# A change to a kernel

A Trainium2 kernel in Tile for eight cores. Each change is traced through the code before it is run; then its result is given, and at the end why.

## The inputs

From the reference program:

~~~python
D_MODEL = 2048
BATCH = 1
SEQ = 128
DEPTH = 1
DEC_BATCH = 1
DEC_SEQ = 512
PAST_LEN = 256
GRID_W = 64
N_HEADS_A = 8
HEAD_K = 128
HEAD_V = 128
WIDTH_A = N_HEADS_A * HEAD_V
N_GROUPS_B = 8
GROUP_C = 128
WIDTH_B = N_GROUPS_B * GROUP_C
MIX_WIDTH = WIDTH_A + WIDTH_B
SGU_CHUNK = 128
DELTA_CHUNK = 64
SHORT_CONV = 5
FFN_CONV = 3
D_FF = 5632
N_MOD = 6
EPS = 1e-6
QK_WIDTH = N_HEADS_A * HEAD_K
QKV_WIDTH = 2 * QK_WIDTH + WIDTH_A
IN_OFFSETS = (QKV_WIDTH, QKV_WIDTH + WIDTH_A, QKV_WIDTH + WIDTH_A + 2 * N_HEADS_A,
              QKV_WIDTH + WIDTH_A + 4 * N_HEADS_A, QKV_WIDTH + WIDTH_A + 4 * N_HEADS_A + WIDTH_B)
P_IN = QKV_WIDTH + WIDTH_A + 4 * N_HEADS_A + 2 * WIDTH_B
kernel_name = "hybrid_gdn_gmlp_flow_step"
_first_inputs = setup_float32
_narrow_inputs = setup_float32
~~~

The reference program's inputs, by name, type and shape, before any split over the cores:

~~~text
x_prompt: bfloat16 [1, 128, 2048]
x_sample: bfloat16 [1, 512, 2048]
state_fwd: bfloat16 [1, 1, 8, 128, 128]
state_bwd: bfloat16 [1, 1, 8, 128, 128]
c: bfloat16 [1, 2048]
c_ctx: bfloat16 [2048]
w_ada: bfloat16 [1, 2048, 12288]
b_ada: bfloat16 [1, 12288]
norm1_w: bfloat16 [1, 2048]
w_in: bfloat16 [1, 2048, 6176]
conv_a_w: bfloat16 [1, 1, 5, 3072]
a_log: bfloat16 [1, 2, 8]
dt_bias: bfloat16 [1, 2, 8]
gdn_norm_w: bfloat16 [1, 128]
sgu_norm_w: bfloat16 [1, 1024]
sgu_w: bfloat16 [1, 8, 128, 128]
sgu_b: bfloat16 [1, 8, 128]
w_out: bfloat16 [1, 2048, 2048]
norm2_w: bfloat16 [1, 2048]
w_up: bfloat16 [1, 2048, 11264]
ffn_conv_w: bfloat16 [1, 3, 3, 11264]
ffn_conv_b: bfloat16 [1, 11264]
w_down: bfloat16 [1, 5632, 2048]
final_norm_w: bfloat16 [2048]
~~~

## The kernel

This version passes the check below. Parts that the changes do not touch are left out, as marked.

~~~python
from collections import deque
import ml_dtypes
import numpy as np
import concourse.bass as bass
from concourse import mybir
F32 = mybir.dt.float32
BF = mybir.dt.bfloat16
A = mybir.AluOpType
AF = mybir.ActivationFunctionType
AX = mybir.AxisListType.X
SP = {mybir.EngineType.SP}
ALLC = ("core_a", "core_b", "hbm")
GROUPS = [list(range(8))]
D = 2048
KT = 16
EPS = 1e-6
FF = 704
LEVELS = (1, 2, 4, 8, 16, 32, 64)
def input_shard_spec():
    return {
        "c": (None, ALLC),
        "c_ctx": (ALLC,),
# ... lines 23 to 31 left out
        "norm2_w": (None, ALLC),
        "final_norm_w": (ALLC,),
    }
def _consts():
    n = np.arange(128)
    p, f = n[:, None], n[None, :]
    ident = (p == f).astype(np.float32)
    cum = np.stack([(p <= f), (p >= f)], 1).astype(np.float32)
    big = np.float32(1e30)
    neg = np.stack(
        [
            np.where(f >= p, 0, -big),
            np.where(f < p, 0, big),
            np.where(f <= p, 0, -big),
            np.where(f > p, 0, big),
        ],
        1,
    ).astype(np.float32)
    mk = []
    for m in LEVELS:
        full = (p // (2 * m) == f // (2 * m)) & ((p // m) % 2 == 0) & ((f // m) % 2 == 1)
        odd = full.reshape(128, 64 // m, 2, m)[:, :, 1].reshape(128, 64)
        fullb = (p // (2 * m) == f // (2 * m)) & ((p // m) % 2 == 1) & ((f // m) % 2 == 0)
        even = fullb.reshape(128, 64 // m, 2, m)[:, :, 0].reshape(128, 64)
        mk.append(np.stack([odd, even], 1) * -1.0)
    mk = np.stack(mk, 1).astype(np.float32)
    ca = np.concatenate([ident, np.ones((128, 128), np.float32)], 1)
    cb = np.concatenate([cum.reshape(128, -1), neg.reshape(128, -1), mk.reshape(128, -1)], 1)
    return ca.astype(ml_dtypes.bfloat16), cb.astype(ml_dtypes.bfloat16)
def kernel(tc, ins, outs):
    nc = tc.nc
    te, ve, se, po, sy = nc.tensor, nc.vector, nc.scalar, nc.gpsimd, nc.sync
    def exchange(out, src, stream=None, **pat):
        with tc.collective(replica_groups=GROUPS, shared_outs=[out], sems=1, stream=stream) as cc:
            (recv,) = cc.sems
            inc = cc.remote_dma_broadcast_einops(out, src, remote_sem=recv, **pat)
            cc.wait_inc(recv, inc, acquire=[out])
    def gather(out, src, pattern="R p f -> S p R f", stream=None):
        exchange(out, src, stream, repeat=pattern)
    def alltoall(out, src, pattern="R p S f -> S p R f", stream=None):
        exchange(out, src, stream, rearrange=pattern)
    pid = nc.partition_id()
    ca_np, cb_np = _consts()
    ca_d = nc.inline_tensor(ca_np, name="csta")
    cb_d = nc.inline_tensor(cb_np, name="cstb")
    per_cm = tc.sbuf_pool(name="per", bufs=1)
    per = per_cm.__enter__()
    bg_cm = tc.sbuf_pool(name="bg", bufs=1, side="right")
    bg = bg_cm.__enter__()
    ps_cm = tc.psum_pool(name="ps", bufs=4)
    psp = ps_cm.__enter__()
    def at(kb, shape, dt, name, bufs=1):
        return bg.tile(shape, dt, name=name, offset=int(kb * 1024), bufs=bufs)
    def bank(tag="f", dt=F32):
        return psp.tile([128, 512 if dt == F32 else 1024], dt, name="ps_" + tag, tag=tag)
    ca = per.tile([128, 256], BF, name="ca")
    sy.dma_start(out=ca[:], in_=ca_d[:, :])
    ident, ones = ca[:, 0:128], ca[:, 128:256]
    stA, stB, stC, stD = (per.tile([128, 128], BF, name="st" + n) for n in "ABCD")
    for st_ in (stB, stA, stD, stC):
        ve.memset(st_[:], 0.0)
    def rows(ap):
        return ap.rearrange("(a p) -> a p", p=128)
    se.dma_start(out=stB[0:2, :], in_=rows(ins["c_ctx"][:]))
    se.dma_start(out=stB[2:4, :], in_=rows(ins["c"][0, :]))
    se.dma_start(out=stA[0:96, :], in_=rows(ins["b_ada"][0, :]))
    se.dma_start(out=stA[96:112, :], in_=rows(ins["norm1_w"][0, :]))
    se.dma_start(out=stA[112:114, :], in_=rows(ins["norm2_w"][0, :]))
    se.dma_start(out=stA[114:116, :], in_=rows(ins["final_norm_w"][:]))
    ada_src = ins["w_ada"][0].rearrange("(k p) n -> p k n", p=128)
    w_in = ins["w_in"][0].rearrange("(t p) n -> p t n", p=128)
    ada1 = at(20, [128, 2, 4096], BF, "ada1")
    m1 = at(20, [128, 64], F32, "m1")
    xt = [at(36 + 4 * i, [128, D], BF, f"x{i}") for i in range(5)]
    wab = per.tile([128, KT, 32], BF, name="wab")
    NCB = 256 + 512 + 7 * 128
    cb = per.tile([128, NCB], BF, name="cb")
    cum = cb[:, 0:256].rearrange("p (d i) -> p d i", d=2)
    negm = cb[:, 256:768]
    zmask = cb[:, 768:NCB].rearrange("p (l i) -> p l i", l=7)
    adb = per.tile([128, 2, 2], BF, name="adb")
    wq = at(20, [128, 3, KT, 128], BF, "wq")
    wt = at(36, [128, 2, KT, 128], BF, "wt")
    wu = at(32, [128, KT, 128], BF, "wu")
    st0 = per.tile([128, 2, 128], BF, name="st0")
    sguw = per.tile([128, 128], BF, name="sguw")
    sgub = per.tile([1, 128], BF, name="sgub")
    snw = per.tile([128, 128], BF, name="snw")
    xo = per.tile([128, 5, 256], BF, name="xo")
    ada2 = [at(56 + 8 * q, [128, 2, 2048], BF, f"ada2_{q}") for q in range(4)]
    wo = at(100, [128, KT, 256], BF, "wo")
    def load_x(i):
        sy.dma_start(out=xt[i][:], in_=ins["x_prompt"][0] if i == 0 else ins["x_sample"][0, (i - 1) * 128 : i * 128, :])
    def load_w(dst, col):
        sy.dma_start(out=dst, in_=w_in[:, :, bass.ds(col + pid * 128, 128)])
    mhalf = per.tile([128, 1], F32, name="mhalf")
    po.memset(mhalf[:], -0.5)
    epst = per.tile([128, 1], F32, name="epst")
    po.memset(epst[:], EPS)
    def rsqrt(out, src):
        return po.tensor_tensor(out, src, mhalf[0 : out.shape[0], :].to_broadcast([out.shape[0], out.shape[-1]]), op=A.pow)
    def rsqrt_act(out, src, scale):
        return se.activation(out, src, AF.Abs_reciprocal_sqrt, scale=scale, bias=epst[0 : out.shape[0], :])
    with tc.manual_schedule(engines=SP):
        for i in range(4):
            load_x(i)
        for h in range(2):
            sy.dma_start(out=ada1[:, :, h * 2048 : h * 2048 + 2048], in_=ada_src[:, :, h * 2048 : h * 2048 + 2048])
        load_x(4)
    pB = bank("f", BF)
    te.transpose(pB[:, 0:128], stB[:], ident)
    csil = per.tile([128, 2, 2], BF, name="csil")
    se.activation(csil[:].rearrange("p k v -> p v k"), pB[:, 0:4].rearrange("p (v k) -> p v k", v=2), AF.Silu)
    pA = bank("f", BF)
    te.transpose(pA[:, 0:128], stA[:], ident)
    colA = per.tile([128, 128], F32, name="colA")
    mods = per.tile([128, 96, 2], F32, name="mods")
    def ada_mm(wtile, lo, n, pm):
        for t in range(n):
            for k in range(2):
                te.matmul(
                    pm[:, (lo + t) * 2 : (lo + t) * 2 + 2],
                    lhsT=wtile[:, k, t * 128 : (t + 1) * 128],
                    rhs=csil[:, k, :],
                    start=k == 0,
                    stop=k == 1,
                )
    def mod_sum(lo, n, rec):
        o = mods[:, lo : lo + n].rearrange("p t v -> p (t v)")
        ve.tensor_reduce(o, rec.rearrange("p r f -> p f r"), axis=AX, op=A.add)
        ve.tensor_tensor(
            mods[:, lo : lo + n],
            mods[:, lo : lo + n],
            colA[:, lo : lo + n].unsqueeze(2).to_broadcast([128, n, 2]),
            op=A.add,
        )
    ssx = per.tile([128, 6], F32, name="ssx")
    rsx = per.tile([128, 6], F32, name="rsx")
    hT = at(0, [128, KT, 640], BF, "hT")
    hflat = hT[:].rearrange("p k t -> p (k t)")
    def ss_act(i, a, b, c):
        se.activation(hflat[:, i * D + a : i * D + b], xt[i][:, a:b], AF.Square, accum_out=ssx[:, c : c + 1])
    def ss_dve(i, a, b, c):
        ve.scalar_tensor_tensor(
            hflat[:, i * D + a : i * D + b], xt[i][:, a:b], 1.0, xt[i][:, a:b], A.mult, A.mult, accum_out=ssx[:, c : c + 1]
        )
    def rstd_x(i):
        ve.tensor_scalar(rsx[:, i : i + 1], ssx[:, i : i + 1], 1.0 / D, EPS, A.mult, A.add)
        rsqrt(rsx[:, i : i + 1], rsx[:, i : i + 1])
    def scale_x(i):
        ve.tensor_scalar(xt[i][:], xt[i][:], rsx[:, i : i + 1], None, A.mult)
    first = per.tile([1, 1], BF, name="first")
    first_f = per.tile([1, 1], F32, name="first_f")
    a1 = per.tile([128, 16, 2], F32, name="a1")
    mr1 = at(88, [128, 8, 64], F32, "mr1")
    pm = bank("f")
    ada_mm(ada1, 0, 32, pm)
    with tc.manual_schedule(engines={mybir.EngineType.DVE, mybir.EngineType.Activation}):
        ve.tensor_copy(first[:], ca[0:1, bass.ds(pid, 1)])
        ss_act(0, 0, D, 0)
        ss_dve(1, 0, D, 1)
        rstd_x(0)
        scale_x(0)
        rstd_x(1)
        ve.tensor_copy(colA[:], pA[:, 0:128])
        ss_act(2, 0, D, 2)
        ss_dve(3, 0, D, 3)
        scale_x(1)
        rstd_x(2)
        rstd_x(3)
        scale_x(2)
        scale_x(3)
        ve.tensor_copy(m1[:], pm[:, 0:64])
        ss_act(4, 0, 1024, 4)
        ss_dve(4, 1024, D, 5)
        ve.tensor_tensor(ssx[:, 4:5], ssx[:, 4:5], ssx[:, 5:6], op=A.add)
        rstd_x(4)
        scale_x(4)
        gather(mr1[:], m1[:])
        mod_sum(0, 32, mr1[:])
        ve.scalar_tensor_tensor(
            a1[:], mods[:, 16:32], 1.0, colA[:, 96:112].unsqueeze(2).to_broadcast([128, 16, 2]), A.add, A.mult
        )
    with tc.manual_schedule(engines=SP):
        load_w(wq[:, 1], 1024)
        sy.dma_start(out=wab[:], in_=w_in[:, :, 4096:4128])
        sy.dma_start(out=cb[:], in_=cb_d[:, :])
        sy.dma_start(out=adb[:, 0, :], in_=ins["a_log"][0].rearrange("d h -> (d h)").partition_broadcast(128))
        sy.dma_start(out=adb[:, 1, :], in_=ins["dt_bias"][0].rearrange("d h -> (d h)").partition_broadcast(128))
        for q in (1, 0, 2):
            sy.dma_start(
                out=stD[5 * q : 5 * q + 5, :], in_=ins["conv_a_w"][0, 0, :, bass.ds(q * 1024 + pid * 128, 128)]
            )
        sy.dma_start(out=stD[15:16, :], in_=ins["gdn_norm_w"][:, :])
        load_w(wq[:, 0], 0)
        load_w(wq[:, 2], 2048)
        for q in range(4):
            sy.dma_start(out=ada2[q][:], in_=ada_src[:, :, 4096 + q * 2048 : 6144 + q * 2048])
        fcw = ins["ffn_conv_w"][0].rearrange("a b n -> (a b) n")
        for h in range(2):
            base = h * 5632
            for t in range(9):
                sy.dma_start(
                    out=stC[h * 45 + t * 5 : h * 45 + t * 5 + 5, :], in_=rows(fcw[t, bass.ds(base + pid * FF, 640)])
                )
            sy.dma_start(out=stC[90:99, h * 64 : h * 64 + 64], in_=fcw[:, bass.ds(base + 640 + pid * FF, 64)])
            sy.dma_start(
                out=stC[99 + 5 * h : 104 + 5 * h, :], in_=rows(ins["ffn_conv_b"][0, bass.ds(base + pid * FF, 640)])
            )
            sy.dma_start(
                out=stC[109:110, h * 64 : h * 64 + 64], in_=ins["ffn_conv_b"][:, bass.ds(base + 640 + pid * FF, 64)]
            )
        load_w(wt[:, 0], 4128 + 1024)
        sy.dma_start(out=snw[:], in_=ins["sgu_norm_w"][0].partition_broadcast(128))
        sy.dma_start(out=sguw[:], in_=ins["sgu_w"][0, 0])
        sy.dma_start(out=sgub[:], in_=ins["sgu_b"][0])
        load_w(wt[:, 1], 3072)
        load_w(wu[:], 4128)
        sy.dma_start(out=st0[:, 0, :], in_=ins["state_fwd"][0, 0, 0])
        sy.dma_start(out=st0[:, 1, :], in_=ins["state_bwd"][0, 0, 0])
        sy.dma_start(
            out=wo[:], in_=ins["w_out"][0].rearrange("(t p) n -> p t n", p=128)[:, :, bass.ds(pid * 256, 256)]
        )
        sy.dma_start(out=xo[:, 0, :], in_=ins["x_prompt"][0, :, bass.ds(pid * 256, 256)])
        sy.dma_start(
            out=xo[:, 1:5, :],
            in_=ins["x_sample"][0].rearrange("(c p) n -> p c n", p=128)[:, :, bass.ds(pid * 256, 256)],
        )
    for t in range(KT):
        pt = bank("fg"[t % 2], BF)
        for i in range(5):
            te.transpose(pt[:, i * 128 : (i + 1) * 128], xt[i][:, t * 128 : (t + 1) * 128], ident)
        for v, lo, hi in ((0, 0, 128), (1, 128, 640)):
            if t % 5 in (1, 3):
                se.activation(
                    hT[:, t, lo:hi], pt[:, lo:hi], AF.Identity, scale=a1[:, t, v : v + 1], bias=mods[:, t, v : v + 1]
                )
            else:
                ve.tensor_scalar(
                    hT[:, t, lo:hi], pt[:, lo:hi], a1[:, t, v : v + 1], mods[:, t, v : v + 1], A.mult, A.add
                )
    CH = (0, 1, 4, 2, 3)
    GR = ((0, 1), (1, 3), (3, 5))
    xpad = at(136, [128, 3, 648], BF, "xpad")
    po.memset(xpad[:, :, 0:2], 0.0)
    po.memset(xpad[:, :, 130:134], 0.0)
    po.memset(xpad[:, :, 646:648], 0.0)
    ZT = []
    for g, (lo, hi) in enumerate(GR):
        n = hi - lo
        zall = at(108 + 4 * lo, [128, 2048 * n], BF, f"zt{g}")
        po.memset(zall[:], 0.0)
        zz = []
        o = 0
        for m in LEVELS:
            w_ = 2 * n * (128 + m)
            zz.append(zall[:, o : o + w_].rearrange("p (q f) -> p q f", q=2 * n))
            o += w_
        ZT.append(zz)
    XX = at(47.5, [128, 5, 2, 256], BF, "XX")
    po.tensor_copy(
        XX[:].rearrange("p c d (s f) -> p (c d s) f", s=2), ident.unsqueeze(1).to_broadcast([128, 20, 128])
    )
    def small(name, dt=F32, shape=(128, 5, 2)):
        return per.tile(list(shape), dt, name=name)
    zm = per.tile([128, 7, 2, 128], BF, name="zm")
    wabs = per.tile([128, KT, 4], BF, name="wabs")
    abt = per.tile([128, 5, 4], F32, name="abt")
    spt, sneg, srel, glog, beta, ebe, lnb = (
        small(n) for n in ("spt", "sneg", "srel", "glog", "beta", "ebe", "lnb")
    )
    ealog = small("ealog", shape=(128, 2))
    ghl = small("ghl", BF, (128, 2, 5, 2))
    gc, ngc, kdx, egl, egc, beg = (small(n) for n in ("gc", "ngc", "kdx", "egl", "egc", "beg"))
    E = per.tile([128, 5, 4, 128], BF, name="E")
    colB = per.tile([128, 16], F32, name="colB")
    gnw = per.tile([128, 1], F32, name="gnw")
    dconv = at(139.875, [128, 15, 128], BF, "dconv")
    kq = at(146.5, [128, 5, 256], BF, "kq")
    kn = at(128, [128, 5, 128], BF, "kn")
    qn = at(129.25, [128, 5, 128], BF, "qn")
    vb = at(130.5, [128, 5, 2, 128], BF, "vb")
    kbg = at(133, [128, 5, 2, 128], BF, "kbg")
    kqT = at(52.5, [128, 5, 256], BF, "kqT")
    vv = at(151.5, [128, 5, 128], BF, "vv")
    ssq, rqk = small("ssq"), small("rqk")
    ja = per.tile([128, 128], BF, name="ja")
    jk = per.tile([128, 128], BF, name="jk")
    colC = per.tile([128, 110], F32, name="colC")
    i32 = per.tile([128, 32], BF, name="i32")
    m2 = per.tile([128, 128], F32, name="m2")
    mo = per.tile([128, 4, 2, 2], F32, name="mo")
    a2 = per.tile([128, 2, 2], F32, name="a2")
    sg = per.tile([128, 5, 128], BF, name="sg")
    gsv = at(149, [128, 5, 128], BF, "gsv")
    uT = at(150.25, [128, 640], BF, "uT")
    sst = per.tile([128, 5], F32, name="sst")
    rsv = per.tile([128, 5], F32, name="rsv")
    ssr = per.tile([128, 8, 5], F32, name="ssr")
    swT = per.tile([128, 128], BF, name="swT")
    obT = per.tile([128, 640], BF, name="obT")
    svn = at(152.75, [128, 5, 128], BF, "svn")
    idf = per.tile([128, 128], F32, name="idf")
    sso = per.tile([128, 5], F32, name="sso")
    rso = per.tile([128, 5], F32, name="rso")
    oaS = [per.tile([128, n], BF, name=f"oaS{q}") for q, n in enumerate((128, 256, 256))]
    og = per.tile([128, 5, 128], BF, name="og")
    Sb = per.tile([128, 2, 4, 128], BF, name="Sb")
    sto = per.tile([128, 2, 128], BF, name="sto")
    xoT = at(42.25, [128, 2, 640], BF, "xoT")
    nth = [0]
    def scratch():
        nth[0] += 1
        return at(44 + nth[0] % 3, [128, 256], F32, f"th{nth[0]}")
    def silu2(dst, src, n):
        for a in range(0, n, 256):
            b = min(n, a + 256)
            th = scratch()
            se.activation(th[:, 0 : b - a], src[:, a:b], AF.Tanh, scale=0.5)
            ve.scalar_tensor_tensor(dst[:, a:b], th[:, 0 : b - a], 1.0, src[:, a:b], A.add, A.mult)
    fills = deque()
    def fill(n):
        while n > 0 and fills:
            fills.popleft()()
            n -= 1
    def fill_project(w, evac_s, evac_p):
        box = {}
        def sample(k):
            if k == 0:
                box["s"] = bank("f")
            for kk in (k, k + 1):
                te.matmul(
                    box["s"][:], lhsT=w[:, kk, :], rhs=hT[:, kk, 128:640], start=kk == 0, stop=kk == KT - 1
                )
            if k == KT - 2:
                evac_s(box["s"][:])
        def prompt(k):
            if k == 0:
                box["p"] = bank("f")
            for kk in range(k, k + 8):
                te.matmul(
                    box["p"][:, 0:128], lhsT=w[:, kk, :], rhs=hT[:, kk, 0:128], start=kk == 0, stop=kk == KT - 1
                )
            if k == KT - 8:
                evac_p(box["p"][:, 0:128])
        p_ = [lambda k=k: prompt(k) for k in range(0, KT, 8)]
        s_ = [lambda k=k: sample(k) for k in range(0, KT, 2)]
        return p_, s_
    def fill_tokmajor(w, evac):
        box = {}
        def piece(i, k):
# ... lines 383 to 392 left out
            if k == 8 and i == 0:
                evac(slice(0, 1), p[:, 0:128])
        return [[lambda i=i, k=k: piece(i, k) for i in c for k in (0, 8)] for c in ((0,), (1, 2, 3, 4))]
    def conv_in(j):
        p_, s_ = fill_project(
            wq[:, j],
            lambda p: se.copy(xpad[:, j, 134:646], p),
            lambda p: ve.tensor_copy(xpad[:, j, 2:130], p),
        )
        fills.extend(p_ + s_)
    def conv5(dst, i, j):
        off = 0 if i == 0 else 132 + (i - 1) * 128
        for s in range(5):
            te.matmul(
                dst, lhsT=xpad[:, j, off + s : off + s + 128], rhs=dconv[:, j * 5 + s, :], start=s == 0, stop=s == 4
            )
    def cols(ap, m, par):
        return ap.rearrange("p (b t m) -> p b t m", t=2, m=m)[:, :, par, :]
    def cols2(ap, m, par):
        return ap.rearrange("p d (b t m) -> p d b t m", t=2, m=m)[:, :, :, par, :]
    def compact(ap, m):
        return ap.rearrange("p d (b m) -> p d b m", m=m)
    def ATt(i, d):
        return E[:, i, 2 * d, :]
    def XT(i, d):
        return XX[:, CH.index(i), d, (1 - d) * 128 : (1 - d) * 128 + 128]
    ET = mybir.EngineType
    ordered = tc.manual_schedule(engines={ET.PE, ET.DVE, ET.Activation, ET.Pool})
    ordered.__enter__()
    ve.tensor_copy(
        wabs[:], wab[:].rearrange("p k (q h) -> p k q h", h=8)[:, :, :, bass.ds(pid, 1)].rearrange("p k q h -> p k (q h)")
    )
    ve.tensor_copy(zm[:], zmask.unsqueeze(2).to_broadcast([128, 7, 2, 128]))
# ... lines 426 to 437 left out
    pB2 = bank("g", BF)
    te.transpose(pB2[:, 0:128], stD[:], ident)
    ve.tensor_copy(abt[:].rearrange("p c q -> p (c q)"), pab[:, 0:20])
    ve.tensor_tensor(spt[:], abt[:, :, 0:2], adb[:, 1, :].unsqueeze(1).to_broadcast([128, 5, 2]), op=A.add)
# ... lines 442 to 455 left out
    ve.tensor_tensor(
        dconv[:],
        ident.unsqueeze(1).to_broadcast([128, 15, 128]),
        colB[:, 0:15].unsqueeze(2).to_broadcast([128, 15, 128]),
        op=A.mult,
# ... lines 461 to 481 left out
    def conv_kq(c):
        i = CH[c]
        pc = bank("g")
        conv5(pc[:, 0:128], i, 0)
        conv5(pc[:, 128:256], i, 1)
        silu2(kq[:, i, :], pc, 256)
    def decays(c):
        i = CH[c]
        pE = bank("f")
        te.matmul(pE[:], lhsT=ident, rhs=negm, start=True, stop=False)
        for d in range(2):
            for h in range(2):
# ... lines 494 to 509 left out
    def norm_a(g):
        lo, hi = GR[g]
        for c in range(lo, hi):
            i = CH[c]
            se.activation(ja[:], kq[:, i, 0:128], AF.Square, accum_out=ssq[:, c, 0:1])
            ve.scalar_tensor_tensor(
                jk[:], kq[:, i, 128:256], 1.0, kq[:, i, 128:256], A.mult, A.mult, accum_out=ssq[:, c, 1:2]
            )
        rg = rqk[:, lo:hi].rearrange("p c a -> p (c a)")
        ve.tensor_scalar(rg, ssq[:, lo:hi].rearrange("p c a -> p (c a)"), 4.0 * EPS, None, A.add)
        return rsqrt(rg, rg)
    def norm_b(g):
        for c in range(*GR[g]):
            i = CH[c]
            ve.tensor_scalar(kn[:, i, :], kq[:, i, 128:256], rqk[:, c, 1:2], None, A.mult)
            ve.tensor_scalar(qn[:, i, :], kq[:, i, 0:128], rqk[:, c, 0:1], 128.0**-0.5, A.mult, A.mult)
            pT = bank("g", BF)
            te.transpose(pT[:, 0:128], qn[:, i, :], ident)
            te.transpose(pT[:, 128:256], kn[:, i, :], ident)
            se.copy(kqT[:, i, :], pT[:, 0:256])
    def norm_c(g):
        for c in range(*GR[g]):
            i = CH[c]
            pG = bank("g")
            te.matmul(pG[:, 0:256], lhsT=kqT[:, i, 128:256], rhs=kqT[:, i, :], start=True, stop=True)
            Ei = E[:, i].rearrange("p (d f) t -> p d (f t)", f=2)
            ve.tensor_tensor(Ei, pG[:, 0:256].unsqueeze(1).to_broadcast([128, 2, 256]), Ei, op=A.mult)
    def conv_v(cs):
        p = bank("f")
        for n, i in enumerate(cs):
            conv5(p[:, n * 128 : (n + 1) * 128], i, 2)
        silu2(vv[:, cs[0] : cs[-1] + 1].rearrange("p c e -> p (c e)"), p, 128 * len(cs))
    box2 = {}
    def ada_piece(q, h):
        if q == 0 and h == 0:
            box2["pm"] = bank("f")
        for t in range(8 * h, 8 * h + 8):
            for k in range(2):
                o = (q * 16 + t) * 2
                te.matmul(
                    box2["pm"][:, o : o + 2],
                    lhsT=ada2[q][:, k, t * 128 : (t + 1) * 128],
                    rhs=csil[:, k, :],
                    start=k == 0,
                    stop=k == 1,
                )
        if q == 3 and h == 1:
            ve.tensor_copy(m2[:], box2["pm"][:, 0:128])
    fills.extend([lambda q=q, h=h: ada_piece(q, h) for q in range(4) for h in range(2)])
    kdec = at(136, [128, 5, 2, 128], BF, "kdec")
    qdec = at(138.5, [128, 5, 2, 128], BF, "qdec")
    qdT = at(141, [128, 5, 2, 128], BF, "qdT")
    nwT = at(143.5, [128, 5, 2, 128], BF, "nwT")
    def kbgs(g):
        for c in range(*GR[g]):
            for d in range(2):
                i = CH[c]
                po.tensor_scalar(kbg[:, i, d, :], kn[:, i, :], beg[:, i, d : d + 1], 0.0, A.mult, A.add)
    wup = {}
    def operands(c):
        i = CH[c]
        for d in range(2):
            po.tensor_scalar(vb[:, i, d, :], vv[:, i, :], beta[:, i, d : d + 1], 0.0, A.mult, A.add)
            po.tensor_scalar(kdec[:, i, d, :], kn[:, i, :], kdx[:, i, d : d + 1], 0.0, A.mult, A.add)
            if i:
                po.tensor_scalar(qdec[:, i, d, :], qn[:, i, :], egc[:, i, d : d + 1], 0.0, A.mult, A.add)
    def modulation():
        box2["mr2"] = at(20, [128, 8, 128], F32, "mr2")
        gather(box2["mr2"][:], m2[:])
        wup_src = ins["w_up"][0].rearrange("(t p) n -> p t n", p=128)
        for j in (3, 0, 1, 2):
            w_ = wup[j] = at(56 + 11 * j, [128, 4, 1408], BF, f"wup{j}")
            for o, c, n in ((0, 0, FF), (768, 5632, 640), (FF, 6272, 64)):
                sy.dma_start(
                    out=w_[:, :, o : o + n], in_=wup_src[:, 4 * j : 4 * j + 4, bass.ds(c + pid * FF, n)]
                )
    def ffn_conv_cols():
        pC_ = bank("g", BF)
        te.transpose(pC_[:, 0:128], stC[:], ident)
        ve.tensor_copy(colC[:], pC_[:, 0:110])
        for q in range(4):
            ve.tensor_copy(i32[32 * q : 32 * q + 32, :], ident[32 * q : 32 * q + 32, 32 * q : 32 * q + 32])
    fills.append(modulation)
    conv_in(2)
    fills.extend([lambda: conv_v((0,)), lambda: conv_v((1, 2)), lambda: conv_v((3, 4))])
    def evac_g(sl, p):
        n = (sl.stop - sl.start) * 128
        silu2(sg[:, sl].rearrange("p c e -> p (c e)"), p, n)
    def evac_sv(sl, p):
        se.activation(gsv[:, sl].rearrange("p c e -> p (c e)"), p, AF.Gelu_apprx_tanh)
        for i in range(sl.start, sl.stop):
            se.activation(ja[:], gsv[:, i, :], AF.Square, accum_out=sst[:, i : i + 1])
    def after_sv():
        gather(ssr[:], sst[:], stream="s")
    for part_ in fill_tokmajor(wt[:, 0], evac_sv):
        fills.extend(part_)
    fills.append(after_sv)
    g_p, g_s = fill_tokmajor(wt[:, 1], evac_g)
    u_p, u_s = fill_project(
        wu,
        lambda p: se.activation(uT[:, 128:640], p, AF.Gelu_apprx_tanh),
        lambda p: se.activation(uT[:, 0:128], p, AF.Gelu_apprx_tanh),
    )
    fills.extend(g_p + u_p)
    fills.append(ffn_conv_cols)
    n_late = len(g_s + u_s)
    fills.extend(g_s + u_s)
    def merge_a(li, m, g):
        lo, hi = GR[g]
        nq = 2 * (hi - lo)
        z = ZT[g][li]
        p1 = bank("g")
        for c in range(lo, hi):
            for d in range(2):
                par = 1 - d
                q = 2 * (c - lo) + d
                te.matmul(
                    p1[:, q * 64 : q * 64 + 64],
                    lhsT=E[:, CH[c], 2 * d + 1, :],
                    rhs=cols(XX[:, c, d, par * 128 : par * 128 + 128], m, par),
                    start=True,
                    stop=True,
                )
        ve.tensor_tensor(
            cols2(z[:, :, m : m + 128], m, 0),
            compact(p1[:, 0 : nq * 64].rearrange("p (q t) -> p q t", t=64), m),
            compact(zm[:, li].rearrange("p c (d t) -> p (c d) t", d=2)[:, 0:nq], m),
            op=A.mult,
        )
        return p1
    def merge_b(li, m, g, p1):
        lo, hi = GR[g]
        nq = 2 * (hi - lo)
        z = ZT[g][li]
        last = m == 64
        for c in range(lo, hi):
            q = 2 * (c - lo)
            zf, zb = z[:, q, 0:128], z[:, q + 1, m : m + 128]
# ... lines 648 to 655 left out
        if last:
            for s, d in ((1, 0), (0, 1)):
                xv = XX[:, lo:hi, d, s * 192 : s * 192 + 64]
                ve.tensor_tensor(xv, xv, pv_[:, s, 0 : hi - lo, d, :], op=A.add)
            return
        XS = XX[:, lo:hi].rearrange("p c d (s f) -> p (c d) s f", s=2)
        for s in range(2):
# ... lines 663 to 669 left out
    def sgu_a():
        ve.tensor_reduce(rsv[:], ssr[:].rearrange("p r f -> p f r"), axis=AX, op=A.add)
        ve.tensor_scalar(rsv[:], rsv[:], 1.0 / 1024, EPS, A.mult, A.add)
        rsqrt(rsv[:], rsv[:])
        pw_ = bank("f", BF)
        te.transpose(pw_[:, 0:128], sguw[:], ident)
        ve.tensor_copy(swT[:], pw_[:, 0:128])
    def sgu_b(ch):
        pmx = bank("f")
        n = len(ch) * 128
        c0 = ch[0] * 128
        for q, i in enumerate(ch):
            ve.scalar_tensor_tensor(svn[:, i, :], gsv[:, i, :], rsv[:, i : i + 1], snw[:], A.mult, A.mult)
            o = pmx[:, q * 128 : q * 128 + 128]
            te.matmul(o, lhsT=svn[:, i, :], rhs=swT[:], start=True, stop=False)
            te.matmul(o, lhsT=ones[0:1, :], rhs=sgub[:], start=False, stop=True)
        ve.tensor_tensor(obT[:, c0 : c0 + n], pmx[:, 0:n], uT[:, c0 : c0 + n], op=A.mult)
# ... lines 687 to 689 left out
    SETS = ((0, 128, 0), (128, 256, 1), (384, 256, 1))
    def out_mm(chunks, lo):
        po_ = bank("g")
        for c, i in enumerate(chunks):
# ... lines 694 to 703 left out
            se.activation(ja[:], o, AF.Square, accum_out=sso[:, lo + c : lo + c + 1])
        return po_
    def out_gate(po_, chunks, lo):
        for c, i in enumerate(chunks):
            ve.scalar_tensor_tensor(
                og[:, lo + c, :], po_[:, c * 128 : (c + 1) * 128], rso[:, lo + c : lo + c + 1], sg[:, i, :], A.mult, A.mult
            )
    def out_a(chunks, lo):
        po_ = out_mm(chunks, lo)
        hi = lo + len(chunks)
        rsqrt_act(rso[:, lo:hi], sso[:, lo:hi], 1.0 / 128)
        out_gate(po_, chunks, lo)
    def out_b(chunks, lo, dst):
        pto = bank("g", BF)
        for c, i in enumerate(chunks):
            te.transpose(pto[:, c * 128 : (c + 1) * 128], og[:, lo + c, :], ident)
        ve.tensor_scalar(dst, pto[:, 0 : len(chunks) * 128], gnw[:], None, A.mult)
    stream = ("a", "b", "a")
    oaG = {}
    obg = {}
    xm = [per.tile([128, 2, n], BF, name=f"xm{q}") for q, n in enumerate((130, 256, 256))]
    rsB, h2, sqs, wbanks, ssgs = {}, {}, {}, {}, {}
    def ob_part(si):
        N = SETS[si][1]
        for t in range(2):
            pb = wbanks[si, t] = bank("f")
            for r in range(8):
                te.matmul(
                    pb[:, 0:N], lhsT=wo[:, 8 + r, t * 128 : (t + 1) * 128], rhs=obg[si][:, r], start=r == 0, stop=False
                )
    def oa_part(si):
# ... lines 735 to 738 left out
                te.matmul(
                    pb[:, 0:N], lhsT=wo[:, r, t * 128 : (t + 1) * 128], rhs=oaG[si][:, r, :], start=False, stop=r == 7
                )
            xc = x1[:, t, c0 : c0 + N]
            ve.scalar_tensor_tensor(xc, pb[:, 0:N], mo[:, 0, t, v : v + 1], xoT[:, t, c0 : c0 + N], A.mult, A.add)
            if t == 0:
                se.mul(xm[si][:, t, 0:N], xc, a2[:, t, v : v + 1])
            else:
                ve.tensor_scalar(xm[si][:, t, 0:N], xc, a2[:, t, v : v + 1], None, A.mult)
        M = N + 2 if si == 0 else N
        h2[si] = at((154, 116.25, 108)[si], [128, 8, 2, M], BF, f"h2_{si}")
        gather(
            h2[si][:].rearrange("p r t f -> p r (t f)"),
            xm[si][:].rearrange("p t f -> p (t f)"),
            stream=("b", "a", "b")[si],
        )
        sqs[si] = at((148.5, 146.5, 147.5)[si], [128, 2, N], BF, f"sq{si}")
        se.activation(sqs[si][:], x1[:, :, c0 : c0 + N], AF.Square)
    def rstd_gather(si):
        nt = SETS[si][1] // 128
        pss = bank("g")
        for c in range(nt):
            for t in range(2):
                te.matmul(
                    pss[:, c : c + 1],
                    lhsT=sqs[si][:, t, c * 128 : (c + 1) * 128],
                    rhs=ones[:, 0:1],
                    start=t == 0,
                    stop=t == 1,
                )
        ssl = per.tile([128, nt], F32, name=f"ssl{si}")
        se.copy(ssl[:], pss[:, 0:nt])
        ssgs[si] = per.tile([128, 8, nt], F32, name=f"ssg{si}")
        gather(ssgs[si][:], ssl[:], stream=("s", "s", None)[si])
    def rstd_bcast(si):
        nt = SETS[si][1] // 128
        rsl = per.tile([128, nt], F32, name=f"rsl{si}")
        ve.tensor_reduce(rsl[:], ssgs[si][:].rearrange("p r f -> p f r"), axis=AX, op=A.add)
        rsqrt_act(rsl[:], rsl[:], 1.0 / D)
        pbc = bank("g")
        for c in range(nt):
            te.matmul(
                pbc[:, c * 128 : (c + 1) * 128],
                lhsT=rsl[:, c : c + 1].to_broadcast([128, 128]),
                rhs=idf[:],
                start=True,
                stop=True,
            )
        rsB[si] = at((34.5, 52.5, 53.5)[si], [128, nt * 128], F32, f"rsB{si}")
        ve.tensor_copy(rsB[si][:], pbc[:, 0 : nt * 128])
    biasC = per.tile([128, 11, 2], F32, name="biasC")
    padsP = at(158.25, [128, 11, 130], BF, "padsP")
    pd = {}
    def pgrid(ct):
        return pd["s"][:, ct, :].rearrange("p (r f) -> p r f", r=10)
    ORDER = (4, 9, 10, 0, 1, 2, 3, 5, 6, 7, 8)
    cnt = [0]
    def wcols(k, ct):
        o = ct * 128 if ct < 5 else 640 if ct == 10 else 768 + (ct - 5) * 128
        return wup[k // 4][:, k % 4, o : o + 128]
    def up(si, ct):
        N = SETS[si][1]
        M = N + 2 if si == 0 else N
        ps_ = bank("f" if ct % 2 else "g")
        for k in range(KT):
            te.matmul(
                ps_[:, 0:M], lhsT=wcols(k, ct), rhs=h2[si][:, k // 2, k % 2, :], start=k == 0, stop=k == KT - 1
            )
        cnt[0] += 1
        if si == 0:
            ve.tensor_copy(biasC[:, ct, :], ps_[:, 128:130])
            ts = at(169.25 + 0.5 * (cnt[0] % 4), [128, 128], F32, f"ts{cnt[0]}")
        else:
            ts = at(100 + cnt[0] % 4, [128, 256], F32, f"ts{cnt[0]}")
        ins_ = ve.tensor_tensor(ts[:], ps_[:, 0:N], rsB[si][:], op=A.mult)
        if si == 0:
            se.activation(padsP[:, ct, 1:129], ts[:], AF.Identity, bias=biasC[:, ct, 0:1])
        else:
            se.activation(
                pgrid(ct)[:, 4 * si - 3 : 4 * si + 1, 1:65],
                ts[:].rearrange("p (r f) -> p r f", r=4),
                AF.Identity,
                bias=biasC[:, ct, 1:2],
            )
        return ins_.ins
    dgp = at(24, [128, 11, 9, 32], BF, "dgp")
    pfills = deque()
    def pfill(n):
        while n > 0 and pfills:
            pfills.popleft()()
            n -= 1
    def diag(ct):
        if ct < 10:
            w_ = colC[:, 0:90].rearrange("p (h t c) -> p h t c", h=2, c=5)[:, ct // 5, :, ct % 5]
        else:
            w_ = colC[:, 90:99]
        po.tensor_tensor(
            dgp[:, ct],
            i32[:].unsqueeze(1).to_broadcast([128, 9, 32]),
            w_.unsqueeze(2).to_broadcast([128, 9, 32]),
            op=A.mult,
        )
    pfills.extend([lambda ct=ct: diag(ct) for ct in range(11)])
    def bcol(blocks, name):
        b = per.tile([128, 4], F32, name=name)
        def row(i):
            for cg, ct in blocks[i]:
                po.tensor_copy(
                    b[32 * cg : 32 * cg + 32, i : i + 1], colC[32 * i : 32 * i + 32, 99 + ct : 100 + ct]
                )
        pfills.extend([lambda i=i: row(i) for i in range(4)])
        return b
    TAIL = (
        ((0, 4), (1, 10), (2, 9)),
        ((0, 4), (1, 10), (2, 9)),
        ((0, 4), (2, 9), (3, 10)),
        ((0, 4), (2, 9), (3, 10)),
    )
    GATE = tuple(tuple((j, j) for j in range(4)) for _ in range(4))
    VAL = tuple(tuple((j, 5 + j) for j in range(4)) for _ in range(4))
    bT, bG, bV = bcol(TAIL, "bT"), bcol(GATE, "bG"), bcol(VAL, "bV")
    po.memset(padsP[:, :, 0:1], 0.0)
    po.memset(padsP[:, :, 129:130], 0.0)
    held = deque()
    def slot(g, li, n=0):
        p1 = merge_a(li, LEVELS[li], g)
        flush()
        held.append((li, LEVELS[li], g, p1))
        fill(n)
    def flush():
        while held:
            merge_b(*held.popleft())
    conv_kq(0)
    norm_a(0)
    conv_kq(1)
    conv_kq(2)
    norm_a(1)
    conv_kq(3)
    conv_kq(4)
    norm_b(0)
    decays(0)
    norm_a(2)
    fill(1)
    norm_c(0)
    decays(1)
    norm_b(1)
    slot(0, 0, 1)
    decays(2)
    flush()
    fill(1)
    kbgs(1)
    norm_b(2)
    norm_c(1)
    slot(0, 1)
    decays(3)
    fill(1)
    flush()
    kbgs(2)
    decays(4)
    norm_c(2)
    slot(0, 2, 2)
    for n, (g, li) in enumerate(
        ((1, 0), (2, 0), (0, 3), (1, 1), (2, 1), (0, 4), (1, 2), (2, 2), (0, 5), (1, 3), (2, 3), (0, 6), (1, 4))
    ):
        slot(g, li, 2 if n < 3 else 3)
        if 5 <= n <= 9:
            operands(n - 5)
        if n == 10:
            own = bass.ds(pid * 2, 2)
            ve.tensor_reduce(
                mo[:].rearrange("p m t v -> p m (t v)"),
                box2["mr2"][:].rearrange("p r (m f) -> p m f r", m=4)[:, :, bass.ds(pid * 4, 4), :],
                axis=AX,
                op=A.add,
# ... lines 913 to 945 left out
    for i in CH[1:]:
        pQ = bank("g", BF)
        for d in range(2):
            te.transpose(pQ[:, d * 128 : d * 128 + 128], qdec[:, i, d, :], ident)
        se.copy(qdT[:, i].rearrange("p d t -> p (d t)"), pQ[:, 0:256])
    slot(1, 6, 2)
# ... lines 952 to 954 left out
    for t in range(2):
        px = bank("f", BF)
        for i in range(5):
            te.transpose(px[:, i * 128 : (i + 1) * 128], xo[:, i, t * 128 : (t + 1) * 128], ident)
        ve.tensor_copy(xoT[:, t, :], px[:, 0:640])
    ve.tensor_copy(idf[:], ident)
    for i in CH[1:]:
        pw = bank("g")
# ... lines 963 to 1023 left out
    pfill(4)
    for ct in ORDER[1:5]:
        up(0, ct)
    ob_part(1)
    oa_part(1)
# ... lines 1029 to 1035 left out
    pfill(99)
    for ct in ORDER[8:]:
        up(0, ct)
    ordered.__exit__(None, None, None)
    str_ = at(149, [128, 8, 256], BF, "str")
    gather(str_[:], sto[:].rearrange("p d e -> p (d e)"), stream="s")
    for d in range(2):
        sy.dma_start(out=outs[2 + d][0, 0].rearrange("h k e -> k h e"), in_=str_[:, :, d * 128 : d * 128 + 128])
    wdn = at(0, [128, 6, D], BF, "wdn")
    wd = ins["w_down"][0]
    def load_wdn(after):
        def load(k, p, n, row):
            x = sy.dma_start(out=wdn[p : p + n, k, :], in_=wd[row : row + n, :])
            tc.add_manual_dep(
                x.ins,
                after.name,
                mybir.DependencyInfo(mybir.DependencyClass.Sync, mybir.DependencyReason.DATA),
                reason="behind the exchanges",
            )
# ... lines 1055 to 1061 left out
    CS = ((0, 128), (128, 192), (320, 320))
    actT = at(45, [128, 6, 640], BF, "actT")
    def conv(blocks, si):
        pcs = [bank("f") for _ in range(4)]
        order = [(i, cg, ct) for i in range(4) for cg, ct in blocks[i]]
        r0, nr = ((1, 0), (0, 3), (3, 5))[si]
        for tap in range(9) if si else range(3, 6):
            dy, dx = tap // 3, tap % 3
            for i, cg, ct in order:
                r = slice(32 * i, 32 * i + 32)
                te.matmul(
                    pcs[i][32 * cg : 32 * cg + 32, 0 : CS[si][1]],
                    lhsT=dgp[r, ct, tap, :],
                    rhs=pgrid(ct)[r, r0 + dy : r0 + dy + nr, dx : dx + 64] if si else padsP[r, ct, dx : dx + 128],
                    start=tap == (0 if si else 3),
                    stop=tap == (8 if si else 5),
                    tile_position=(32 * i, 32 * cg),
                    skip_group_check=True,
                )
        return pcs
    gts = {}
    def conv_tail(si):
        c0, N = CS[si]
        pcs = conv(TAIL, si)
        base = (165.25, 116.25, 119.25)[si]
        u_ = N / 512
        gtl = at(base + 4 * u_, [128, 2, N], BF, f"gtl{si}")
        gt5 = [at(base + (6 + q) * u_, [128, N], BF, f"gt5{si}_{q}") for q in range(2)]
        c = slice(c0, c0 + N)
        for i in range(4):
# ... lines 1092 to 1108 left out
    def conv_gate(si):
        c0, N = CS[si]
        gts[si] = at((165.25, 116.25, 119.25)[si], [128, 4, N], BF, f"gts{si}")
        pcs = conv(GATE, si)
        for i in range(4):
            se.activation(gts[si][:, i, :], pcs[i][:, 0:N], AF.Silu, bias=bG[:, i : i + 1])
    def conv_val(si):
        c0, N = CS[si]
        pcs = conv(VAL, si)
        for i in range(4):
            ve.scalar_tensor_tensor(
                actT[:, i, c0 : c0 + N], pcs[i][:, 0:N], bV[:, i : i + 1], gts[si][:, i, :], A.add, A.mult
            )
    KORD = (4, 5, 0, 1, 2, 3)
    DOWN = (
# ... lines 1124 to 1153 left out
    def finish_a(g):
# ... lines 1155 to 1164 left out
        for t in range(2):
            pr = bank("fg"[t])
            for r in range(8):
                te.matmul(
                    pr[:, 0:N], lhsT=ident, rhs=rec[:, r, t * N : t * N + N], start=r == 0, stop=r == 7
                )
            ve.scalar_tensor_tensor(
# ... lines 1172 to 1177 left out
        for q, (o, n) in enumerate(tiles):
            py = bank("f", BF)
            for t in range(2):
                te.transpose(py[0:n, t * 128 : t * 128 + 128], xf[:, t, o : o + n], ident)
            for t in range(2):
                te.matmul(
# ... lines 1184 to 1190 left out
    def finish_b(g):
# ... lines 1192 to 1194 left out
        rsy = per.tile([128, nt], F32, name=f"rsy{g}")
# ... lines 1196 to 1198 left out
        for q, (o, n) in enumerate(tiles):
# ... lines 1200 to 1202 left out
            dst = outs[1][0, c0 + o - 128 : c0 + o - 128 + n, :] if c0 else outs[0][0]
            sy.dma_start(out=dst, in_=yo[0:n].rearrange("p r f -> p (r f)"))
    rstd_bcast(1)
    for n, ct in enumerate(ORDER):
        x_ = up(1, ct)
        if n == 0:
            load_wdn(x_)
# ... lines 1210 to 1215 left out
    rstd_bcast(2)
    for n, ct in enumerate(ORDER):
        up(2, ct)
        if n == 1:
            conv_tail(1)
# ... lines 1221 to 1250 left out
~~~

## The check

Each version is built for the chip and then run in the instruction-level simulator with its race detector on. The run must end, and the outputs must be finite and agree with the reference within bounds. A version can fail by a data race, a semaphore race, a deadlock, NaN or inf, wrong values, a read of memory that it has not written, or a refusal by the build. The simulator fills memory that was never written with NaN and refuses most reads of bytes that still belong to an earlier tile. Tile gives a tile its slot at its first write; tiles of one tag take their slots in the order in which the code first writes them, while other ready work may be reordered; a deadlock over slots is found when the kernel is built. The race detector takes semaphore waits and drains, with what follows from them, as order. Queue order serves between TensorE's matmuls and transposes, except in the row-tile case below; on another engine it does not order a compute instruction's write after an earlier compute instruction's read, whatever the distance. It also counts as data races, when nothing orders them, two engines on one PSUM bank and 32-partition quadrant, reads included; two matmuls from different row tiles of one tiling mode into one bank and quadrant; and two Pool instructions in which different Q7 cores both read or both write the same 16 partitions, the cores being counted from each operand's start partition. A wait on an engine's compute instruction covers its earlier compute instructions. Most reads of SBUF or PSUM bytes last written under another tensor's name are refused, padding included.

## Change 1, to the kernel above

~~~diff
--- before.py
+++ after.py
@@ -87,8 +87,9 @@
     ca = per.tile([128, 256], BF, name="ca")
     sy.dma_start(out=ca[:], in_=ca_d[:, :])
     ident, ones = ca[:, 0:128], ca[:, 128:256]
-    stA, stB, stC, stD = (per.tile([128, 128], BF, name="st" + n) for n in "ABCD")
-    for st_ in (stB, stA, stD, stC):
+    stA, stB, stD = (per.tile([128, 128], BF, name="st" + n) for n in "ABD")
+    stE = at(166.25, [10, 1408], BF, "stE")
+    for st_ in (stB, stA, stD):
         ve.memset(st_[:], 0.0)
     def rows(ap):
         return ap.rearrange("(a p) -> a p", p=128)
@@ -228,19 +229,9 @@
         for q in range(4):
             sy.dma_start(out=ada2[q][:], in_=ada_src[:, :, 4096 + q * 2048 : 6144 + q * 2048])
         fcw = ins["ffn_conv_w"][0].rearrange("a b n -> (a b) n")
-        for h in range(2):
-            base = h * 5632
-            for t in range(9):
-                sy.dma_start(
-                    out=stC[h * 45 + t * 5 : h * 45 + t * 5 + 5, :], in_=rows(fcw[t, bass.ds(base + pid * FF, 640)])
-                )
-            sy.dma_start(out=stC[90:99, h * 64 : h * 64 + 64], in_=fcw[:, bass.ds(base + 640 + pid * FF, 64)])
-            sy.dma_start(
-                out=stC[99 + 5 * h : 104 + 5 * h, :], in_=rows(ins["ffn_conv_b"][0, bass.ds(base + pid * FF, 640)])
-            )
-            sy.dma_start(
-                out=stC[109:110, h * 64 : h * 64 + 64], in_=ins["ffn_conv_b"][:, bass.ds(base + 640 + pid * FF, 64)]
-            )
+        for o, c, n in ((0, 0, FF), (768, 5632, 640), (FF, 6272, 64)):
+            sy.dma_start(out=stE[0:9, o : o + n], in_=fcw[:, bass.ds(c + pid * FF, n)])
+            sy.dma_start(out=stE[9:10, o : o + n], in_=ins["ffn_conv_b"][:, bass.ds(c + pid * FF, n)])
         load_w(wt[:, 0], 4128 + 1024)
         sy.dma_start(out=snw[:], in_=ins["sgu_norm_w"][0].partition_broadcast(128))
         sy.dma_start(out=sguw[:], in_=ins["sgu_w"][0, 0])
@@ -317,7 +308,7 @@
     ssq, rqk = small("ssq"), small("rqk")
     ja = per.tile([128, 128], BF, name="ja")
     jk = per.tile([128, 128], BF, name="jk")
-    colC = per.tile([128, 110], F32, name="colC")
+    colC = per.tile([128, 11, 10], F32, name="colC")
     i32 = per.tile([128, 32], BF, name="i32")
     m2 = per.tile([128, 128], F32, name="m2")
     mo = per.tile([128, 4, 2, 2], F32, name="mo")
@@ -583,10 +574,14 @@
                 sy.dma_start(
                     out=w_[:, :, o : o + n], in_=wup_src[:, 4 * j : 4 * j + 4, bass.ds(c + pid * FF, n)]
                 )
+    def wcol0(ct):
+        return ct * 128 if ct < 5 else 640 if ct == 10 else 768 + (ct - 5) * 128
     def ffn_conv_cols():
         pC_ = bank("g", BF)
-        te.transpose(pC_[:, 0:128], stC[:], ident)
-        ve.tensor_copy(colC[:], pC_[:, 0:110])
+        for ct in range(11):
+            o = wcol0(ct)
+            te.transpose(pC_[:, ct * 10 : ct * 10 + 10], stE[:, o : o + 128], ident[0:10, 0:10])
+        ve.tensor_copy(colC[:].rearrange("p c t -> p (c t)"), pC_[:, 0:110])
         for q in range(4):
             ve.tensor_copy(i32[32 * q : 32 * q + 32, :], ident[32 * q : 32 * q + 32, 32 * q : 32 * q + 32])
     fills.append(modulation)
@@ -794,7 +789,7 @@
     ORDER = (4, 9, 10, 0, 1, 2, 3, 5, 6, 7, 8)
     cnt = [0]
     def wcols(k, ct):
-        o = ct * 128 if ct < 5 else 640 if ct == 10 else 768 + (ct - 5) * 128
+        o = wcol0(ct)
         return wup[k // 4][:, k % 4, o : o + 128]
     def up(si, ct):
         N = SETS[si][1]
@@ -828,10 +823,7 @@
             pfills.popleft()()
             n -= 1
     def diag(ct):
-        if ct < 10:
-            w_ = colC[:, 0:90].rearrange("p (h t c) -> p h t c", h=2, c=5)[:, ct // 5, :, ct % 5]
-        else:
-            w_ = colC[:, 90:99]
+        w_ = colC[:, ct, 0:9]
         po.tensor_tensor(
             dgp[:, ct],
             i32[:].unsqueeze(1).to_broadcast([128, 9, 32]),
@@ -844,7 +836,7 @@
         def row(i):
             for cg, ct in blocks[i]:
                 po.tensor_copy(
-                    b[32 * cg : 32 * cg + 32, i : i + 1], colC[32 * i : 32 * i + 32, 99 + ct : 100 + ct]
+                    b[32 * cg : 32 * cg + 32, i : i + 1], colC[32 * i : 32 * i + 32, ct, 9:10]
                 )
         pfills.extend([lambda i=i: row(i) for i in range(4)])
         return b
~~~

### Trace

1. The diff, hunk by hunk.
 - Hunk 1: `stC` (per pool, 128 x 128 BF) and its memset go. `stE = at(166.25, [10, 1408], BF)` arrives in the bg pool without a memset.
 - Hunk 2: the 24 DMAs into `stC` go (2 halves x (9 + 1 + 1 + 1)). Six DMAs into `stE[0:9]` and `stE[9:10]` arrive on SP.
 - Hunk 3: `colC` changes from [128, 110] to [128, 11, 10] F32.
 - Hunk 4: `wcol0` is added. `ffn_conv_cols` makes 11 transposes [10,128] -> [128,10] into one `g` bank, then one copy.
 - Hunk 5: `wcols` calls `wcol0`.
 - Hunk 6: `diag` reads `colC[:, ct, 0:9]`.
 - Hunk 7: `bcol` reads `colC[.., ct, 9:10]`.

2. Space and place of `stE`. A row is 1408 x 2 = 2816 B = 2.75 KiB, so it occupies 166.25 to 169.0 KiB.
 - Printed neighbours: `padsP` is 11 x 130 x 2 = 2860 B from 158.25, ending near 161.04. `h2_0` is 8 x 2 x 130 x 2 = 4160 B from 154, ending near 158.06. The set-0 `ts` tiles start at 169.25, above 169.0, and end at 171.25, so bg does not grow. The per pool loses 256 B.
 - Overlapping printed tiles: `gts`, `gtl` and `gt5` of set 0. `gts0` covers 165.25 to 166.25 and only touches. `gtl0` starts at 165.25 + 4 x 0.25 = 166.25 and runs to 166.75; `gt5` covers 166.75 to 167.25.
 - Their first writes are in the convolutions of set 0, which need `padsP` and `dgp`. `dgp` comes from `colC`, so from the transposes that last read `stE`. The dependency already runs in the right direction, and Tile adds the release wait.
 - The places of `x1` and `pd["s"]` are left out, so they are not judged.

3. Could the slot of `stE` make a cycle? Its first write is an SP DMA in the middle of the manual SP list, and no printed earlier tile lies at 166.25, so that DMA waits for no release of its own bytes. Its reader is `ffn_conv_cols`.
 - Printed fills ahead of it: 8 `ada_piece`, `modulation`, 10 of `conv_in(2)`, 3 `conv_v`, 10 of `wt[:, 0]`, `after_sv`, 2 of `g_p`, 2 of `u_p`, which makes 37. It is the 38th.
 - Printed pops: 6 before the loop, 6 over n = 0..2, then 3 per trip. At n = 11 the count is 12 + 27 = 39, so it is issued there if the left-out lines change no counts. That precedes every printed `up(0, ct)` and every convolution. No printed tile over 166.25 to 169 is first written earlier, so no cycle appears.

4. Are all bytes of `stE` written before the read? Trips (o, n): (0, 704), (768, 640), (704, 64).
 - They cover 0..703, 768..1407 and 704..767, so all 1408 columns. Rows 0..8 come from `fcw`, row 9 from the bias. The transposes read only the ten existing rows, so losing the memset leaves nothing unwritten.
 - Source bounds for pid = 7: 7 x 704 = 4928. First trip ends at 5632. Second: 5632 + 4928 + 640 = 11200. Third: 6272 + 4928 + 64 = 11264 = 2 x 5632. All are in range.
 - Shapes: `fcw` slice [9, n] against `stE[0:9]`, and `ffn_conv_b` slice [1, n] against `stE[9:10]`. A DMA may start at partition 9; the engines read from partition 0.

5. Does each column land where it did before?
 - ct = 0: o = 0, first-half columns 0..127, as old row `t*5 + 0`.
 - ct = 7: o = 768 + 256 = 1024, second-half columns 256..383. The old row was `45 + t*5 + 2`, with block ct % 5 = 2 of half 1, the same data.
 - ct = 9: o = 1280, ending at 1408, the end of the tile.
 - ct = 10: o = 640. Partitions 0..63 are first-half columns 640..703; partitions 64..127 are `stE` columns 704..767, which hold second-half columns 640..703. The old tile had `h * 64` in the same order.
 - `wcol0` is the expression that `wcols` had, so the weights agree too. It is defined before either caller runs.

6. The transposes. In: [10, 128] BF; identity: `ident[0:10, 0:10]`; out: `pC_[:, ct*10 : ct*10+10]`, BF.
 - `out = in.T @ identity` contracts over 10 partitions and gives 128 x 10, matching. The output dtype equals the input dtype.
 - Does the narrow output damage neighbours? The Trainium skill's PSUM page says that a transpose of 2-byte elements writes two slots as one 4-byte word, and that each element is right for unit step, even length and a 4-byte start. Starts are 20 x ct bytes (0, 20, ..., 100, ..., 200), all multiples of 4, and the count is 10. All 11 are safe.
 - The same page says such a transpose overwrites and clears the bank's bits as `first_mm` does; the data of earlier outputs stay, and no accumulation is open in this bank.
 - Row tiles: every input starts at partition 0, so no two transposes here come from different row tiles. Their columns are disjoint, and TensorE queue order serves.

7. The evacuation. `ve.tensor_copy` reads `pC_[:, 0:110]`, exactly 11 x 10 written columns. The target `p c t -> p (c t)` is contiguous, 440 B, as large as the old `colC`. VectorE may read BF from PSUM and writes F32 to SBUF. Tile makes it wait for the last transpose, which covers the earlier ones, so PE and DVE do not meet in the bank. The `g` bank is still one tile in the same place in code order.

8. Readers of `colC`.
 - `diag(ct)`: `colC[:, ct, 0:9]` is [128, 9], tap t at position t, since `stE` row t is tap t. The unsqueeze and broadcast give [128, 9, 32], the shape of `dgp[:, ct]`. The step along taps is now 1 instead of 5, legal for Pool in SBUF.
 - `bcol`: bias was at 99 + ct, where 99..103 are half 0, 104..108 half 1, 109 the tail. Now it is `[ct, 9]`, the same values. Start partitions 32i and 32cg are unchanged, so the Q7 core sets are as before.

9. Removed waits. The DMAs into `stC` waited for its memset; both go together. `stA`, `stB` and `stD` keep theirs. The six new DMAs write disjoint rows or columns, so nothing among them needs order. The transposes wait for the DMAs whose bytes they read, through Tile; `stE[:, 640:768]` spans two column ranges, and hence four DMAs, all tracked by name.

10. Weighing. The riskiest new access is the packed 10-column BF transpose. It closes on `ct * 10` being even and on the copy reading exactly 0:110. The next is the fixed place of `stE`, which meets only later set-0 tiles among the printed lines. What remains open is a left-out tile over 166.25 to 169.0. No printed line leads to a failure, so the forecast is a pass.

Verdict before the run: it passes the check (chance of passing: 87 in 100).

### Result

The version passed the check.

## Why change 1 passed

A near version read memory that it had not written, or went out of bounds:

~~~text
concourse.bass_interp.WorkerFailure: Worker process crashed during simulation: 2 (exit code 1), 3 (exit code 1), 5 (exit code 1), 6 (exit code 1), 7 (exit code 1), 8 (exit code 1)
Worker 2 raised ValueError: stC_114: access pattern [[640, 9], [1, 640]] at element offset 0, with 2-byte elements, spans bytes [0, 1280) of each partition, counted from the tensor's first byte there, but the tensor's bytes there are [0, 256). On trn2 a run past the end does not wrap into the next partition: it lands on whatever is allocated after the tensor in the same one. Keep the access inside the tensor, or allocate one tensor that covers the whole range
[cut]
~~~

From that version to this one (the hunks that bear on the fault; 3 others are left out):

~~~diff
--- before.py
+++ after.py
@@ -88,6 +88,7 @@
     sy.dma_start(out=ca[:], in_=ca_d[:, :])
     ident, ones = ca[:, 0:128], ca[:, 128:256]
-    stA, stB, stC, stD = (per.tile([128, 128], BF, name="st" + n) for n in "ABCD")
-    for st_ in (stB, stA, stD, stC):
+    stA, stB, stD = (per.tile([128, 128], BF, name="st" + n) for n in "ABD")
+    stE = at(166.25, [10, 1408], BF, "stE")
+    for st_ in (stB, stA, stD):
         ve.memset(st_[:], 0.0)
     def rows(ap):
@@ -229,17 +230,7 @@
             sy.dma_start(out=ada2[q][:], in_=ada_src[:, :, 4096 + q * 2048 : 6144 + q * 2048])
         fcw = ins["ffn_conv_w"][0].rearrange("a b n -> (a b) n")
-        for h in range(2):
-            base = h * 5632
-            sy.dma_start(
-                out=stC[h * 45 : h * 45 + 45, :].rearrange("(t c) p -> t c p", c=5),
-                in_=fcw[:, bass.ds(base + pid * FF, 640)].rearrange("t (c p) -> t c p", p=128),
-            )
-            sy.dma_start(out=stC[90:99, h * 64 : h * 64 + 64], in_=fcw[:, bass.ds(base + 640 + pid * FF, 64)])
-            sy.dma_start(
-                out=stC[99 + 5 * h : 104 + 5 * h, :], in_=rows(ins["ffn_conv_b"][0, bass.ds(base + pid * FF, 640)])
-            )
-            sy.dma_start(
-                out=stC[109:110, h * 64 : h * 64 + 64], in_=ins["ffn_conv_b"][:, bass.ds(base + 640 + pid * FF, 64)]
-            )
+        for o, c, n in ((0, 0, FF), (768, 5632, 640), (FF, 6272, 64)):
+            sy.dma_start(out=stE[0:9, o : o + n], in_=fcw[:, bass.ds(c + pid * FF, n)])
+            sy.dma_start(out=stE[9:10, o : o + n], in_=ins["ffn_conv_b"][:, bass.ds(c + pid * FF, n)])
         load_w(wt[:, 0], 4128 + 1024)
         sy.dma_start(out=snw[:], in_=ins["sgu_norm_w"][0].partition_broadcast(128))
@@ -584,8 +575,12 @@
                     out=w_[:, :, o : o + n], in_=wup_src[:, 4 * j : 4 * j + 4, bass.ds(c + pid * FF, n)]
                 )
+    def wcol0(ct):
+        return ct * 128 if ct < 5 else 640 if ct == 10 else 768 + (ct - 5) * 128
     def ffn_conv_cols():
         pC_ = bank("g", BF)
-        te.transpose(pC_[:, 0:128], stC[:], ident)
-        ve.tensor_copy(colC[:], pC_[:, 0:110])
+        for ct in range(11):
+            o = wcol0(ct)
+            te.transpose(pC_[:, ct * 10 : ct * 10 + 10], stE[:, o : o + 128], ident[0:10, 0:10])
+        ve.tensor_copy(colC[:].rearrange("p c t -> p (c t)"), pC_[:, 0:110])
         for q in range(4):
             ve.tensor_copy(i32[32 * q : 32 * q + 32, :], ident[32 * q : 32 * q + 32, 32 * q : 32 * q + 32])
@@ -829,8 +824,5 @@
             n -= 1
     def diag(ct):
-        if ct < 10:
-            w_ = colC[:, 0:90].rearrange("p (h t c) -> p h t c", h=2, c=5)[:, ct // 5, :, ct % 5]
-        else:
-            w_ = colC[:, 90:99]
+        w_ = colC[:, ct, 0:9]
         po.tensor_tensor(
             dgp[:, ct],
~~~

The place where it could most easily have broken is the staging of the convolution weights, which the near version got wrong. It viewed 45 rows of `stC` as `"(t c) p -> t c p"`. The message gives the result: pattern `[[640, 9], [1, 640]]`, bytes [0, 1280) of each partition, in a tensor that has 256 there. The message says that a run past the end does not wrap into the next partition. The Trainium skill's SBUF and DMA pages give the rule behind it: the partition comes from dim 0 alone, and later dims run on along the same partition. The blocks c = 1 to 4 would have landed past each row's end.

This version gives the blocks no partition step. `stE` has ten rows of 1408 elements, 2816 bytes. `out=stE[0:9, o : o + n]` keeps tap on dim 0 and runs of 704, 640 and 64 inside the row; the furthest ends at 768 + 640 = 1408.

Moving blocks to partitions is now TensorE's work: `stE[:, o : o + 128]` with `ident[0:10, 0:10]` gives ten columns per `ct`. Starts of 20 × ct bytes and an even count satisfy the skill's pairing rule for 2-byte transposes, and the copy reads just the 110 written columns. `colC[:, ct, 0:9]` then holds the taps that `diag` needs.

The trace in hindsight. Steps 4 to 6 decided it: full coverage of 1408 columns, the block mapping, and the packed transposes.

Step 8 has one slip: "The step along taps is now 1 instead of 5". That holds for ct < 10; for ct = 10 the removed `colC[:, 90:99]` already had step 1. Nothing depends on it.

The fill count of step 3 recounts: 37 entries precede `ffn_conv_cols`, and 12 + 27 = 39 pops by n = 11. It rests on left-out lines changing no counts, as stated there. Step 2 also relies on unseen lines, for the writes of `gtl0` and `gt5` and for other tiles over 166.25 to 169.0. The pass settles those doubts for the check; a chip run is not run.

To carry over. When many small DMAs into an SBUF tile are merged, check that only dim 0 of the SBUF side steps partitions and that each later run ends inside the tensor's row. If blocks then move to partitions by packed 2-byte transposes, check that each output has unit step, a 4-byte start and an even count.
